# A change to a kernel

A Trainium2 kernel in raw Bass for eight cores. Each change is traced through the code before it is run; then its result is given, and at the end why.

## The inputs

From the reference program:

~~~python
D_MODEL = 1024
BATCH = 1
SEQ = 1024
DEPTH = 1
HEAD_DIM = D_MODEL // 16
ATTN_HEADS = 8
ATTN_KV_HEADS = 2
ATTN_GROUP = ATTN_HEADS // ATTN_KV_HEADS
ATTN_WIDTH = ATTN_HEADS * HEAD_DIM
KV_WIDTH = ATTN_KV_HEADS * HEAD_DIM
WINDOW = 128
BLOCK = 128
ROPE_THETA = 10000.0
POOL_WINDOWS = (2, 4, 8, 16)
POOL_GROUPS = 4
POOL_WIDTH = D_MODEL - ATTN_WIDTH
POOL_CH = POOL_WIDTH // POOL_GROUPS
MIX_WIDTH = ATTN_WIDTH + POOL_WIDTH
IN_WIDTH = ATTN_WIDTH + 2 * KV_WIDTH + POOL_WIDTH
PEER_HEADS = 8
PEER_N_KEYS = 128
PEER_N_EXPERTS = PEER_N_KEYS * PEER_N_KEYS
PEER_TOPK = 16
PEER_QDIM = 256
PEER_HALF = PEER_QDIM // 2
PEER_CHUNK = 128
DEEPNORM_ALPHA = (2.0 * DEPTH) ** 0.25
DEEPNORM_BETA = (8.0 * DEPTH) ** -0.25
LN_EPS = 1e-5
kernel_name = "hybrid_swa_sink_pool_peer_deepnorm_adaln"
_drawn_inputs = setup_inputs
def setup_inputs(seed: int = 0) -> dict:
    key = jax.random.key(seed)
    ks = jax.random.split(key, 20)
    def nrm(k, shape, s):
        return jax.random.normal(k, shape, jnp.float32) * s
    col_scale = jnp.concatenate([
        jnp.ones((ATTN_WIDTH + KV_WIDTH,), jnp.float32),
        jnp.full((KV_WIDTH + POOL_WIDTH,), DEEPNORM_BETA, jnp.float32)])
    return {
        "x": nrm(ks[0], (BATCH, SEQ, D_MODEL), 1.0),
        "c": nrm(ks[1], (BATCH, D_MODEL), 1.0),
        "w_ada": nrm(ks[2], (DEPTH, D_MODEL, 6 * D_MODEL), 0.1 * D_MODEL ** -0.5),
        "b_ada": nrm(ks[3], (DEPTH, 6 * D_MODEL), 0.02),
        "w_in": nrm(ks[4], (DEPTH, D_MODEL, IN_WIDTH), D_MODEL ** -0.5) * col_scale,
        "attn_sinks": nrm(ks[5], (DEPTH, ATTN_HEADS), 1.0),
        "w_pool": nrm(ks[6], (DEPTH, POOL_GROUPS, POOL_CH, POOL_CH), POOL_CH ** -0.5),
        "pool_scale": 1.0 + nrm(ks[7], (DEPTH, POOL_WIDTH), 0.02),
        "w_out": nrm(ks[8], (DEPTH, MIX_WIDTH, D_MODEL), DEEPNORM_BETA * MIX_WIDTH ** -0.5),
        "ln1_g": 1.0 + nrm(ks[9], (DEPTH, D_MODEL), 0.02),
        "ln1_b": nrm(ks[10], (DEPTH, D_MODEL), 0.02),
        "w_pq": nrm(ks[11], (DEPTH, D_MODEL, PEER_HEADS * PEER_QDIM), D_MODEL ** -0.5),
        "peer_k1": nrm(ks[12], (DEPTH, PEER_N_KEYS, PEER_HALF), PEER_HALF ** -0.5),
        "peer_k2": nrm(ks[13], (DEPTH, PEER_N_KEYS, PEER_HALF), PEER_HALF ** -0.5),
        "peer_u": nrm(ks[14], (DEPTH, PEER_N_EXPERTS, D_MODEL), D_MODEL ** -0.5),
        "peer_v": nrm(ks[15], (DEPTH, PEER_N_EXPERTS, D_MODEL), DEEPNORM_BETA),
        "ln2_g": 1.0 + nrm(ks[16], (DEPTH, D_MODEL), 0.02),
        "ln2_b": nrm(ks[17], (DEPTH, D_MODEL), 0.02),
    }
def setup_inputs(seed=0):
    import zlib
    import numpy as np
    out = dict(_drawn_inputs(seed))
    spreads = {}
    factors = {'attn_sinks': 8.0, 'pool_scale': 3.447, 'ln2_g': 2.86, 'ln2_b': 2.874}
    for name, (base, spread) in spreads.items():
        noise = np.random.default_rng([zlib.crc32(name.encode()), seed]).standard_normal(out[name].shape)
        drawn = base * np.exp(spread * noise) if base else spread * noise
        out[name] = __import__('jax').numpy.asarray(drawn.astype(out[name].dtype))
    for name, factor in factors.items():
        out[name] = (out[name] * factor).astype(out[name].dtype)
    return out
~~~

## The kernel

This version passes the check below. Parts that the changes do not touch are left out, as marked.

~~~python
from contextlib import ExitStack
import concourse.bass as bass
from concourse import mybir
ALU = mybir.AluOpType
ACT = mybir.ActivationFunctionType
AX = mybir.AxisListType
F32 = mybir.dt.float32
U32 = mybir.dt.uint32
CORES = 8
P = 128
D = 1024
DC = D // P
NB = 512
HD = 64
HALF = HD // 2
HEADS, KV_HEADS = 8, 2
QW, KVW = HEADS * HD, KV_HEADS * HD
ROTATED = HEADS + KV_HEADS
POOLS = (2, 4, 8, 16)
PG = len(POOLS)
PW = D - QW
QKV_W = QW + 2 * KVW
IN_W = QKV_W + PW
PEER_HEADS, KEYS, TOPK = 8, 128, 16
HALF_Q = 128
STEPS = PEER_HEADS * TOPK
FIRST = 2
ALPHA = 2.0 ** 0.25
EPS = 1e-5
NEG = -1e30
LOWEST = -3.0e38
RECTS = ((0, 2, 16), (2, 5, 5), (5, 8, 2), (8, 16, 1))
CAND = sum((a1 - a0) * w for a0, a1, w in RECTS)
SHIFT1, SCALE1, GATE1, SHIFT2, SCALE2, GATE2 = range(6)
KIND_ORDER = (SCALE1, SHIFT1, GATE1, SCALE2, SHIFT2, GATE2)
PIECE_J = 2
PIECES = DC // PIECE_J
ROWS = ("ln1_g", "ln1_b", "ln2_g", "ln2_b", GATE1, SCALE2, SHIFT2, GATE2)
ROW = {name: n for n, name in enumerate(ROWS)}
C_IDENT = 0
C_COUNT = C_IDENT + P
C_WIDTH = C_COUNT + CAND
M_MASK = 0
M_BAND = M_MASK + 2 * P
M_COS = M_BAND + PG * 2 * P
M_SIN = M_COS + 2 * HALF
M_WIDTH = M_SIN + 2 * HALF
PREV, OWN = 0, 1
OUT_PARTS = (slice(0, 5 * P), slice(5 * P, D))
SLOT = 2 * D
TILE = P // 2
PAIRED = 120
FOLD_AT = PAIRED + 4
HOT = 16
PER_SLOT = 2
HOT_SLOTS = HOT // PER_SLOT
RING = 15
NORM_AT = 105
UP, PICK, DOWN, MOD = "up", "pick", "down", "modulation"
UP_AFTER = (7, 7, 13, 19, 23, 29, 33, 39)
DOWN_AFTER = tuple(k | 1 for k in range(103, 103 + 2 * HOT_SLOTS, 2))
MOD_AFTER = (59, 65, 71, 77)
GATE_AT = MOD_AFTER[-1] + 3
EARLY_ROUTES, SECOND_ROUTE = 2, 3
ROUTE_AFTER = dict(zip(range(EARLY_ROUTES, PEER_HEADS), (8, 16, 24, 32, 40, 48)))
SOFT_AFTER = {21: (2, 3), 37: (4, 5), 52: (6, 7)}
SHARE_AFTER = {23: (2, 3), 39: (4, 5), 54: (6, 7)}
HALVES_AFTER, TURN_AT, SPREAD_FROM = 54, 55, 57
PAIRS_BY_QUERY = {7: 4}
PICKS_BY_QUERY = 2 * sum(PAIRS_BY_QUERY.values())
SOFT_BY_QUERY = {3: 0}
GELU_AT = UP_AFTER[-1] + 3
ORDERS = (0, 24)
MIXED_FROM = 2
H2_AT = (17,)
INDEX_AT = {11: (2, 3, 0), 19: (3, 2, 1), 27: (4, 3, 2), 35: (5, 2, 3), 43: (6, 2, 3), 51: (7, 2, 3)}
GATES_AT = {25: (2, 3, 2), 41: (4, 2, 3), 55: (6, 3, 4)}
BATCH, GROUP = 4, 32
BATCHES, GROUPS, PER_GROUP = P // BATCH, P // GROUP, GROUP // BATCH
ROW_BUFS = 4
WEIGHT_LAG = 3
COLD = float(KEYS * KEYS)
def ring_order():
    order = [(UP, n) for n, k in enumerate(UP_AFTER) if k < 0]
    for k in range(STEPS):
        order.append((PICK, k))
        order += [(UP, n) for n, after in enumerate(UP_AFTER) if after == k]
        order += [(DOWN, n) for n, after in enumerate(DOWN_AFTER) if after == k]
        order += [(MOD, n) for n, after in enumerate(MOD_AFTER) if after == k]
    return order
ORDER = ring_order()
TURN = {event: n for n, event in enumerate(ORDER)}
def spread_after(b):
    return SPREAD_FROM + 1 * b // 1
def order_of(k):
    return (k // 2 + 1) % len(ORDERS) if k >= MIXED_FROM * TOPK else 0
def arrived(turn):
    return 16 * sum({PICK: 1, MOD: 0}.get(ORDER[n][0], PER_SLOT) for n in range(turn % RING, turn + 1, RING))
def on_vector(kind, n):
    return kind in (SCALE1, SHIFT1, GATE1, SCALE2) or (kind == SHIFT2 and n < PIECES - 1)
def pieces_used(kind, n):
    order = [(k, m) for k in KIND_ORDER for m in range(PIECES) if on_vector(k, m) == on_vector(kind, n)]
    return order.index((kind, n)) + 1
def of_block(tensor, a):
    return tensor.rearrange("p (x a y) -> p x a y", a=4, y=8)[:, :, a, :]
def of_order(tensor, n):
    return tensor.rearrange("p (b f) -> p b f", f=2 * len(ORDERS))[:, :, 2 * (n - 1):2 * n]
def of_mixed(tensor):
    return tensor.rearrange("p (b f) -> p b f", f=2 * len(ORDERS))[:, :, 0:2 * (len(ORDERS) - 1)]
class Chain:
    def __init__(self, eng, sem):
        self.eng, self.sem, self.n = eng, sem, 0
    def step(self, ins):
        ins.then_inc(self.sem, 1)
        self.n += 1
    def wait(self):
        self.eng.wait_ge(self.sem, self.n)
    def link(self, ins):
        self.step(ins)
        self.wait()
def build(nc, d):
    with ExitStack() as ctx:
        sb = lambda n, s, t=F32: ctx.enter_context(nc.sbuf_tensor(n, s, t))
        sem = lambda n: ctx.enter_context(nc.semaphore(n))
        spare = sb("spare", [P, SLOT])
        early, win = sb("early", [P, 4 * SLOT]), sb("w_in_then_mix_then_wpq", [P, 5 * SLOT])
        wout, wada = sb("w_out_then_wpq", [P, 4 * SLOT]), sb("w_ada_pieces", [P, PIECES, PIECE_J, D])
# ... lines 128 to 135 left out
        ada_slot = [wada[:, n, :, :].rearrange("p j n -> p (j n)") for n in range(PIECES)]
        wpq = [s.rearrange("p (j n) -> p j n", j=DC) for s in (*ada_slot[0:3], *in_slot)]
        slots = [ada_slot[3], early[:, 3 * SLOT:4 * SLOT], *out_slot[0:2], spare[:, :], *ada_slot[0:3], *out_slot[2:4], *in_slot]
        hot_w = early[:, 0:HOT * P].rearrange("p (c t) -> p c t", c=HOT)
        uT = early[:, HOT * P:HOT * P + 2 * D].rearrange("p (b j e) -> p b j e", b=2, j=DC)
        one_col = early[:, HOT * P:HOT * P + 2 * GROUP * HOT].rearrange("p (b t c) -> p b t c", b=2, t=GROUP)
        ln2 = early[:, HOT * P:HOT * P + 2 * D].rearrange("p (a n) -> p a n", a=2)
        one_row = early[:, HOT * P + 2 * GROUP * HOT:HOT * P + 2 * GROUP * HOT + ROW_BUFS * BATCH * P].rearrange("p (b t e) -> p b t e", b=ROW_BUFS, t=BATCH)
        h2_last = early[:, 3 * SLOT - D:3 * SLOT]
        at = [0]
        def mix_buffer(width):
            at[0] += width
            return win[:, at[0] - width:at[0]]
        s_all = mix_buffer(HEADS * 2 * P).rearrange("p (h k) -> p h k", h=HEADS)
        rot_a, rot_b, qk = (mix_buffer((ROTATED + KV_HEADS) * HD) for _ in range(3))
        qT = mix_buffer(QW).rearrange("p (j t) -> p j t", t=P)
        kT = mix_buffer(2 * P).rearrange("p (b t) -> p b t", b=2)
        pin = mix_buffer(2 * PW).rearrange("p (b n) -> p b n", b=2)
        at[0] = DC * QKV_W
# ... lines 155 to 159 left out
        ident, count = const[:, C_IDENT:C_IDENT + P], const[:, C_COUNT:C_COUNT + CAND]
# ... lines 161 to 176 left out
        hid, act_u, weight, diag = sb("hid", [P, STEPS]), sb("act_u", [P, STEPS]), sb("weight", [P, STEPS]), sb("diag", [P, 4, P])
# ... lines 178 to 182 left out
        turn_keys, square, key_of_rank, before = (z[:, n * P:(n + 1) * P] for n in range(4))
# ... lines 184 to 194 left out
        ps = ctx.enter_context(nc.psum_tensor("ps", [P, 8 * NB], F32))
        bank = lambda b, n=1: ps[:, b * NB:(b + n) * NB]
# ... lines 197 to 214 left out
        gate_done, gate_ready, scale2_done, shift2_done = sem("gate_done"), sem("gate_ready"), sem("scale2_done"), sem("shift2_done")
        out_done, var_ready, rstd_ready, h2_ready = sem("out_done"), sem("var_ready"), sem("rstd_ready"), sem("h2_ready")
        h2_turned, h2T_ready, x1_ready = sem("h2_turned"), sem("h2T_ready"), sem("x1_ready")
        q_done, qT_ready, key_scores_done, score_ready = sem("q_done"), sem("qT_ready"), sem("key_scores_done"), sem("score_ready")
        top_ready, soft_done, route_ready, gates_ready = sem("top_ready"), sem("soft_done"), sem("route_ready"), sem("gates_ready")
        hid_ready, gelu_done, weight_ready, diag_ready = sem("hid_ready"), sem("gelu_done"), sem("weight_ready"), sem("diag_ready")
        by_pick_taken = sem("by_pick_taken")
        late_row_copied = sem("late_row_copied")
        spare_clear = sem("spare_clear")
        order_ready, h2_turn_done, h2_moved = sem("order_ready"), sem("h2_turn_done"), sem("h2_moved")
        index_turned, index_moved, index_ready = sem("index_turned"), sem("index_moved"), sem("index_ready")
        gates_turned, gates_moved = sem("gates_turned"), sem("gates_moved")
        gate2_in = [sem(f"gate2_in{n}") for n in range(PIECES)]
        slot_free, out_ready = sem("slot_free"), sem("out_ready")
        square_ready, norms_done, rank_ready, hot_keys_done, up_ready = sem("square_ready"), sem("norms_done"), sem("rank_ready"), sem("hot_keys_done"), sem("up_ready")
        u_turned, uT_ready, hot_hid_done, hot_gelu_done = sem("u_turned"), sem("uT_ready"), sem("hot_hid_done"), sem("hot_gelu_done")
        halves_ready, by_pick_turned, row_ones_ready = sem("halves_ready"), sem("by_pick_turned"), sem("row_ones_ready")
        spread_done, hot_w_ready, down_ready = sem("spread_done"), sem("hot_w_ready"), sem("down_ready")
        tile_ready, paired_copied = sem("tile_ready"), sem("paired_copied")
# ... lines 234 to 236 left out
        def _(sp):
            def load_kind(kind, first=0, end=PIECES):
                for n in range(first, end):
                    if kind != KIND_ORDER[0]:
                        before = KIND_ORDER[KIND_ORDER.index(kind) - 1]
                        sp.wait_ge(ada_by_dve if on_vector(before, n) else ada_by_pe, pieces_used(before, n))
                    sp.dma_start(wada[:, n, :, :], d["w_ada"][kind, n]).then_inc(ada_in[n], 16)
            sp.dma_start(c_col[:, :], d["c"]).then_inc(c_in, 16)
# ... lines 245 to 268 left out
            for n in range(PIECES):
                turn = TURN[MOD, n]
                sp.wait_ge(slot_free, turn - RING + 1)
                sp.dma_start(slots[turn % RING].rearrange("p (j n) -> p j n", j=PIECE_J), d["w_ada"][GATE2, n]).then_inc(gate2_in[n], 16)
            for n, cols in enumerate(OUT_PARTS):
                sp.wait_ge(out_ready, n + 1)
# ... lines 275 to 277 left out
        def _(pool):
# ... lines 279 to 290 left out
            def root(n):
                pool.wait_ge(var_ready, n + 1)
                nc.gpsimd.tensor_tensor(rstd[:, n, 0:1], rstd[:, n, 1:2], power[:, :], ALU.pow).then_inc(rstd_ready, 1)
            by_half = d["uv"].rearrange("e (a n) -> (e a) n", a=2)
            def slot_of(turn):
# ... lines 296 to 307 left out
                else:
                    pool.wait_ge(slot_free, turn - RING + 1)
                return turn % RING
            def gather_hot(turn, n, index):
                slot = slot_of(turn)
                for c in range(PER_SLOT):
                    pool.indirect_dma_start(slots[slot][:, c * D:(c + 1) * D], None, by_half,
                                            bass.IndirectOffsetOnAxis(ap=index[:, n * PER_SLOT + c:n * PER_SLOT + c + 1], axis=0),
                                            bounds_check=2 * KEYS * KEYS - 1, oob_is_err=False).then_inc(uv_in[slot], 16)
            def gather_pick(turn, k):
                h = k // TOPK
# ... lines 319 to 351 left out
        def _(act):
# ... lines 353 to 357 left out
            def norm_row(n):
                act.wait_ge(row_done, n + 1)
                copy(ln1[:, n, :], bank(4 + 2 * n, 2)).then_inc(row_copied, 1)
# ... lines 361 to 398 left out
            def set_order(dst, src):
                for a in range(4):
                    last = copy(of_block(dst, a), of_block(src, 3 - a))
                last.then_inc(order_ready, 1)
# ... lines 403 to 408 left out
            def copy_query(h):
                act.wait_ge(q_done, h + 1)
                if h >= 2:
                    act.wait_ge(key_scores_done, h - 1)
                copy(peer_qT[:, h % 2, :, :], bank(2 + h % 2)[:, 0:2 * P].rearrange("p (a t) -> p a t", a=2)).then_inc(qT_ready, 1)
            def copy_score(h):
                act.wait_ge(key_scores_done, h + 1)
                copy(score[:, h, :, :], bank(h % 2)[:, 0:2 * KEYS].rearrange("p (a k) -> p a k", a=2)).then_inc(score_ready, 1)
            def softmax(h):
                act.wait_ge(top_ready, h + 1)
                nc.scalar.activation(soft[:, h, :], soft[:, h, :], ACT.Exp, accum_out=soft_sum[:, h, 0:1]).then_inc(soft_done, 1)
            def weights(k):
                act.wait_ge(hid_ready, k + 1)
                nc.scalar.activation(act_u[:, k:k + 1], hid[:, k:k + 1], ACT.Gelu).then_inc(gelu_done, 1)
                act.wait_ge(gelu_done, k + 1)
                if k % TOPK == 0:
                    act.wait_ge(gates_ready, k // TOPK + 1)
                    if k >= MIXED_FROM * TOPK:
                        act.wait_ge(gates_moved, k // TOPK // 2)
                gate_k = (mixed_gates if order_of(k) else gates)[:, k:k + 1]
                copy(weight[:, k:k + 1], act_u[:, k:k + 1], gate_k).then_inc(weight_ready, 1)
                act.wait_ge(weight_ready, k + 1)
                behind = 8 if k < PAIRED else 4
                if k >= behind:
                    act.wait_ge(slot_free, TURN[PICK, k - behind] + 1)
                if k < PAIRED:
                    copy(tile_diag[:, k % 8, :], tile_orders[order_of(k)], weight[:, k:k + 1]).then_inc(diag_ready, 1)
                else:
                    copy(diag[:, k % 4, :], ident_orders[order_of(k)], weight[:, k:k + 1]).then_inc(diag_ready, 1)
            def move_h2(n):
                act.wait_ge(h2_turn_done, n + 1)
                copy(h2_orders[n + 1], bank(0, 2)).then_inc(h2_moved, 1)
            def move_index(h, b, _):
                act.wait_ge(index_turned, h - MIXED_FROM + 1)
                copy(of_mixed(mixed_f[:, h, :]), of_mixed(bank(b)[:, 0:TOPK])).then_inc(index_moved, 1)
            def move_gates(h, b, _):
                act.wait_ge(gates_turned, h // 2)
                copy(of_mixed(mixed_gates[:, h * TOPK:(h + 2) * TOPK]), of_mixed(bank(b)[:, 2 * TOPK:4 * TOPK])).then_inc(gates_moved, 1)
            def turned_rows(c):
                act.wait_ge(u_turned, c + 1)
                if c >= 2:
                    act.wait_ge(hot_hid_done, c - 1)
                copy(uT[:, c % 2, :, :], bank(0, 2).rearrange("p (j e) -> p j e", j=DC)).then_inc(uT_ready, 1)
            def late_norm_row(n):
                act.wait_ge(row_done, 3 + n)
                copy(ln2[:, n, :], bank(0, 2)).then_inc(late_row_copied, 1)
            def hot_gelu(g):
                act.wait_ge(hot_hid_done, 4 * g + 4)
                nc.scalar.activation(hot_w[:, 4 * g:4 * g + 4, :], bank(2 + g % 2).rearrange("p (c t) -> p c t", c=4), ACT.Gelu).then_inc(hot_gelu_done, 1)
# ... lines 458 to 475 left out
            for what, n in ORDER:
# ... lines 477 to 481 left out
                elif what == PICK:
# ... lines 483 to 500 left out
                    if n == PAIRED + 1:
                        act.wait_ge(slot_free, TURN[PICK, PAIRED - 1] + 1)
                        for half in range(2):
                            copy(paired[:, half * D:(half + 1) * D], bank(4 + 2 * half, 2)).then_inc(paired_copied, 1)
        @block.tensor
        def _(pe):
            mm = nc.tensor.matmul
            def bias_row(b, half, row, start):
                return mm(bank(b + half), pick_row[:, row, :], rows[:, half * NB:(half + 1) * NB], start=start, stop=True)
            def add_piece(b, kind, n, start, stop):
                pe.wait_ge(ada_in[n], 16 * (KIND_ORDER.index(kind) + 1))
                for j in range(PIECE_J):
                    for half in range(2):
                        last = mm(bank(b + half), c_rep[:, n * PIECE_J + j, :], wada[:, n, j, half * NB:(half + 1) * NB],
                                  start=(start and j == 0), stop=(stop and j == PIECE_J - 1))
                last.then_inc(ada_by_pe, 1)
            def summed_rows(b, kind, acc, pieces=PIECES):
                pe.wait_ge(ada_by_dve, pieces_used(kind, pieces - 1))
                for half in range(2):
                    last = mm(bank(b + half), ones[:, :], acc[:, half * NB:(half + 1) * NB], start=(pieces == PIECES), stop=True)
                return last
            pe.wait_ge(set_up, 2)
            pe.wait_ge(rep_ready, 2)
            def norm_row(n):
                for half in range(2):
                    last = bias_row(4 + 2 * n if n < 2 else 0, half, n, True)
                last.then_inc(row_done, 1)
# ... lines 528 to 539 left out
            def project(j0, j1, w, *parts):
                for j in range(j0, j1):
                    for b, block_of, src, width in parts:
                        last = mm(bank(b)[:, 0:width], hT[:, j, block_of * P:(block_of + 1) * P], w[:, j, src:src + width],
                                  start=(j == 0), stop=(j == DC - 1))
                return last
# ... lines 546 to 557 left out
            nc.tensor.transpose(bank(3)[:, 0:P], qk[:, QW + KVW:QW + 2 * KVW], ident)
            nc.tensor.transpose(bank(3)[:, P:2 * P], qk[:, QW:QW + KVW], ident).then_inc(qk_turned, 1)
            project(DC - 2, DC, w_pin, (2, OWN, 0, PW)).then_inc(pool_in_done, 1)
            pe.wait_ge(qkT_ready, 1)
# ... lines 562 to 568 left out
            def turn_probs(n):
                pe.wait_ge(probs_ready, n // 2 + 1)
                if n >= 2:
                    pe.wait_ge(pT_ready, n - 1)
                for i in range(4):
                    hd, b = 2 * n + i // 2, i % 2
                    last = nc.tensor.transpose(bank(2 + n % 2)[:, i * P:(i + 1) * P], s_all[:, hd, b * P:(b + 1) * P], ident)
                last.then_inc(pT_done, 1)
# ... lines 577 to 591 left out
            def project_out(js, start):
                for j in js:
                    for half in range(2):
                        last = mm(bank(half), mixT[:, j, :], w_out[:, j, half * NB:(half + 1) * NB], start=(start and j == js[0]), stop=(not start and j == js[-1]))
                return last
# ... lines 597 to 606 left out
            pe.wait_ge(square_ready, 1)
            mm(bank(2)[:, 0:KEYS], ones[:, :], square, start=True, stop=True).then_inc(norms_done, 1)
            project_out(range(4, DC), True)
            pe.wait_ge(x_ready, 1)
            summed_rows(6, GATE1, acc_c).then_inc(gate_done, 1)
            pe.wait_ge(mixa_ready, 1)
            project_out(range(4), False).then_inc(out_done, 1)
            summed_rows(4, SCALE2, acc_d).then_inc(scale2_done, 1)
            pe.wait_ge(rank_ready, 1)
            mm(bank(2)[:, KEYS:KEYS + HOT], turn_keys, key_of_rank[:, 0:HOT], start=True, stop=True).then_inc(hot_keys_done, 1)
            pe.wait_ge(gate_ready, 1)
            add_piece(6, SHIFT2, PIECES - 1, True, False)
# ... lines 619 to 624 left out
            def queries(h):
                e = h % 2
                pe.wait_ge(wpq_in[h], 16)
                if h == 0:
                    pe.wait_ge(h2T_ready, 2)
                if h >= 2:
                    pe.wait_ge(qT_ready, h - 1)
                for a in range(2):
                    for j in range(DC):
                        last = mm(bank(2 + e)[:, a * P:(a + 1) * P], wpq[h][:, j, a * HALF_Q:(a + 1) * HALF_Q], h2T[:, j, :],
                                  start=(j == 0), stop=(j == DC - 1))
                last.then_inc(q_done, 1)
            def key_scores(h):
                e = h % 2
                pe.wait_ge(qT_ready, h + 1)
                if h >= 2:
                    pe.wait_ge(score_ready, h - 1)
                for a in range(2):
                    last = mm(bank(e)[:, a * KEYS:(a + 1) * KEYS], peer_qT[:, e, a, :], keysT[:, a, :], start=True, stop=True)
                last.then_inc(key_scores_done, 1)
            def add_half(k, half):
                slot = slots[TURN[PICK, k] % RING]
                return mm(bank(2 + half), diag[:, k % 4, :], slot[:, D + half * NB:D + (half + 1) * NB], start=False, stop=(k == STEPS - 1))
            def add_expert(k):
                pe.wait_ge(diag_ready, k + 1)
                add_half(k, 0)
                add_half(k, 1).then_inc(slot_free, 1)
            def add_pair(k):
                pe.wait_ge(diag_ready, k + 2)
                for half in range(2):
                    for c in range(2):
                        slot, cols = slots[TURN[PICK, k + c] % RING], slice(c * TILE, (c + 1) * TILE)
                        for r in range(2):
                            rows_r = slice(r * TILE, (r + 1) * TILE)
                            last = mm(bank(4 + 2 * r + half)[cols, :], tile_diag[rows_r, (k + c) % 8, :], slot[rows_r, D + half * NB:D + (half + 1) * NB],
                                      start=(k == 0), stop=(k == PAIRED - 2))
                        if half == 1:
                            last.then_inc(slot_free, 1)
            def fold_pairs():
                pe.wait_ge(paired_copied, 2)
                for half in range(2):
                    for r in range(2):
                        mm(bank(2 + half)[r * TILE:(r + 1) * TILE, :], ident_tile[:, :], paired[:, r * D + half * NB:r * D + (half + 1) * NB], start=False, stop=False)
            def turn_h2(m, k):
                pe.wait_ge(order_ready, 2)
                pe.wait_ge(uT_ready, PER_SLOT * sum(after < k for after in UP_AFTER))
                if m >= 1:
                    pe.wait_ge(h2_moved, m)
                for half in range(2):
                    cols = slice(half * NB, (half + 1) * NB)
                    last = mm(bank(half), ident_orders[m + 1], h2[:, cols], start=True, stop=True)
                last.then_inc(h2_turn_done, 1)
            def small_bank_free(k):
                pe.wait_ge(index_moved, sum(at < k for at in INDEX_AT))
                pe.wait_ge(gates_moved, sum(at < k for at in GATES_AT))
            def turn_index(k, h, b, gelus):
                pe.wait_ge(order_ready, 2)
                pe.wait_ge(route_ready, 2 * (h + 1))
                if gelus:
                    pe.wait_ge(hot_gelu_done, gelus)
                small_bank_free(k)
                if k in GATES_AT:
                    pe.wait_ge(gates_moved, sum(at <= k for at in GATES_AT))
                for n in range(1, len(ORDERS)):
                    last = mm(of_order(bank(b)[:, 0:TOPK], n), ident_orders[n], of_order(expert_f[:, h, :], n), start=True, stop=True)
                last.then_inc(index_turned, 1)
            def turn_gates(k, h, b, gelus):
                pe.wait_ge(gates_ready, h + 2)
                pe.wait_ge(hot_gelu_done, gelus)
                small_bank_free(k)
                for n in range(1, len(ORDERS)):
                    last = mm(of_order(bank(b)[:, 2 * TOPK:4 * TOPK], n), ident_orders[n], of_order(gates[:, h * TOPK:(h + 2) * TOPK], n), start=True, stop=True)
                last.then_inc(gates_turned, 1)
            def turn_rows(c):
# ... lines 699 to 701 left out
                turn = TURN[UP, c // PER_SLOT]
                pe.wait_ge(uv_in[turn % RING], arrived(turn))
                if c == 0:
                    pe.wait_ge(score_ready, PEER_HEADS)
# ... lines 706 to 711 left out
            def hot_hidden(c):
                pe.wait_ge(uT_ready, c + 1)
                if c % 4 == 0:
                    small_bank_free(UP_AFTER[min(c + 1, HOT - 1) // PER_SLOT] + 1)
                if c >= 8 and c % 4 == 0:
                    pe.wait_ge(hot_gelu_done, c // 4 - 1)
                for j in range(DC):
                    last = mm(bank(2 + c // 4 % 2)[:, (c % 4) * P:(c % 4 + 1) * P], uT[:, c % 2, j, :], h2T[:, j, :], start=(j == 0), stop=(j == DC - 1))
                    if c % PER_SLOT == 0 and j == 0:
                        last.then_inc(slot_free, 1)
                last.then_inc(hot_hid_done, 1)
            def turn_by_pick():
                pe.wait_ge(uT_ready, HOT)
                pe.wait_ge(h2_moved, len(H2_AT))
                pe.wait_ge(halves_ready, 1)
                for a, src in enumerate((half_f[:, 0, :], half_f[:, 1, :], shares)):
                    last = nc.tensor.transpose(bank(0)[:, a * P:(a + 1) * P], src, ident)
                last.then_inc(by_pick_turned, 1)
            def spread(b):
                g = b * BATCH // GROUP
                pe.wait_ge(row_ones_ready, b + 1)
                if b == 0:
                    pe.wait_ge(hot_gelu_done, HOT // 4)
                    small_bank_free(STEPS)
                if b % PER_GROUP == 0 and g >= 2:
                    pe.wait_ge(hot_w_ready, g - 1)
                for t in range(b * BATCH, (b + 1) * BATCH):
                    last = mm(bank(2 + g % 2)[:, (t % GROUP) * HOT:(t % GROUP + 1) * HOT], one_row[:, b % ROW_BUFS, t % BATCH, :], one_col[:, g % 2, t % GROUP, :],
                              start=True, stop=True)
                last.then_inc(spread_done, 1)
            def add_hot(n):
                turn = TURN[DOWN, n]
                if n == 0:
                    pe.wait_ge(hot_w_ready, GROUPS)
                pe.wait_ge(uv_in[turn % RING], arrived(turn))
                for c in range(n * PER_SLOT, (n + 1) * PER_SLOT):
                    v_rows = slots[turn % RING][:, (c % PER_SLOT) * D:(c % PER_SLOT + 1) * D]
                    for half in range(2):
                        last = mm(bank(2 + half), hot_w[:, c, :], v_rows[:, half * NB:(half + 1) * NB], start=(c == 0), stop=False)
                last.then_inc(slot_free, 1)
            def add_modulation(n):
                turn = TURN[MOD, n]
                if n == 0:
                    pe.wait_ge(by_pick_taken, 1)
                pe.wait_ge(gate2_in[n], 16)
                for j in range(PIECE_J):
                    for half in range(2):
                        last = mm(bank(half), c_rep[:, n * PIECE_J + j, :], slots[turn % RING][:, j * D + half * NB:j * D + (half + 1) * NB],
                                  start=(n == 0 and j == 0), stop=False)
                last.then_inc(slot_free, 1)
                if n == PIECES - 1:
                    bias_row(0, 0, ROW[GATE2], False)
                    bias_row(0, 1, ROW[GATE2], False).then_inc(gate_done, 1)
            pe.wait_ge(keys_in, 16)
            pe.wait_ge(up_ready, 1)
# ... lines 767 to 777 left out
            for what, n in ORDER[:-2]:
# ... lines 779 to 789 left out
                elif PICKS_BY_QUERY <= n < PAIRED and n % 2 == 1:
                    if n in H2_AT:
                        turn_h2(H2_AT.index(n), n)
                    if n in GATES_AT:
                        turn_gates(n, *GATES_AT[n])
                    if n in INDEX_AT:
                        turn_index(n, *INDEX_AT[n])
                    if n == TURN_AT:
                        turn_by_pick()
                    for b in range(BATCHES):
                        if spread_after(b) in (n - 2, n - 1):
                            spread(b)
                    add_pair(n - 1)
                    if n == NORM_AT:
                        pe.wait_ge(gate_ready, 2)
                        norm_row(2)
                    if n == NORM_AT + 4:
                        pe.wait_ge(late_row_copied, 1)
                        norm_row(3)
                elif n >= PAIRED:
                    add_expert(n)
                    if n == FOLD_AT:
                        fold_pairs()
            pe.wait_ge(diag_ready, STEPS - 1)
            add_half(STEPS - 2, 0)
            pe.wait_ge(diag_ready, STEPS)
            pe.wait_ge(last_v_in, 16)
            add_half(STEPS - 1, 0).then_inc(slot_free, 1)
            add_half(STEPS - 2, 1)
            add_half(STEPS - 1, 1).then_inc(slot_free, 1)
        @block.vector
        def _(dve):
            V = nc.vector
            chain = Chain(dve, dve_chain)
            dve.wait_ge(head_in, 32)
            V.tensor_tensor(ident_tile[:, :], ident[:, 0:TILE], ident[:, TILE:P], ALU.add).then_inc(tile_ready, 1)
            for lo in range(0, P, CAND):
                chain.step(V.tensor_scalar(iota_row[:, lo:min(lo + CAND, P)], count[:, 0:min(CAND, P - lo)], float(lo), None, ALU.add))
# ... lines 828 to 833 left out
            dve.wait_ge(silu_done, 1)
            def sum_chunks(kind, acc, j0=0, j1=DC, init=None):
                for j in range(j0, j1):
                    n, in_piece = j // PIECE_J, j % PIECE_J
# ... lines 838 to 863 left out
            for j in range(DC):
                V.tensor_scalar(hT[:, j, :], hT[:, j, :], mod_col[:, 0, j:j + 1], mod_col[:, 1, j:j + 1], ALU.mult, ALU.add).then_inc(hT_ready, 1)
            dve.wait_ge(mix_in, 64)
            dve.wait_ge(proj_done, 1)
# ... lines 868 to 882 left out
            def scores_and_max(r):
                hs = slice(4 * r, 4 * r + 4)
                dve.wait_ge(scores_done, r + 1)
                V.scalar_tensor_tensor(s_all[:, hs, :], bank(2 * r, 2).rearrange("p (n k) -> p n k", n=4), HD ** -0.5,
                                       mix_const[:, M_MASK:M_MASK + 2 * P].unsqueeze(1).to_broadcast([P, 4, 2 * P]), ALU.mult, ALU.add).then_inc(s_ready, 1)
                dve.wait_ge(s_ready, r + 1)
                chain.link(V.tensor_reduce(small[:, 0, hs], s_all[:, hs, :], AX.X, ALU.max))
                chain.link(V.tensor_tensor(small[:, 0, hs], small[:, 0, hs], sink[:, hs], ALU.max))
                V.tensor_tensor(small[:, 3, hs], sink[:, hs], small[:, 0, hs], ALU.subtract)
                V.tensor_scalar(small[:, 1, hs], small[:, 0, hs], -1.0, None, ALU.mult).then_inc(negm_ready, 1)
            def denominators(r):
                hs = slice(4 * r, 4 * r + 4)
                dve.wait_ge(exp_done, r + 1)
                chain.link(V.tensor_tensor(small[:, 0, hs], small[:, 2, hs], small[:, 3, hs], ALU.add))
                V.reciprocal(small[:, 4, hs], small[:, 0, hs]).then_inc(rden_ready, 1)
# ... lines 898 to 924 left out
            def norm_root(n):
                chain.wait()
                chain.link(V.bn_aggr(mv[:, n, :], stats[:, n, :, :]))
                V.tensor_scalar_add(rstd[:, n, 1:2], mv[:, n, 1:2], EPS).then_inc(var_ready, 1)
            def centred(dst, n, gain):
                return V.scalar_tensor_tensor(dst, z[:, :], mv[:, n, 0:1], gain, ALU.subtract, ALU.mult)
# ... lines 931 to 946 left out
            dve.wait_ge(rstd_ready, 1)
            V.scalar_tensor_tensor(h2[:, :], h2[:, :], rstd[:, 0, 0:1], fold[:, 1, :], ALU.mult, ALU.add).then_inc(h2_ready, 1)
            chain.link(centred(x[:, :], 0, ln1[:, 0, :]))
            V.scalar_tensor_tensor(x[:, :], x[:, :], rstd[:, 0, 0:1], ln1[:, 1, :], ALU.mult, ALU.add).then_inc(x1_ready, 1)
            def route_keys(h):
                dve.wait_ge(score_ready, h + 1)
# ... lines 953 to 973 left out
            def route_picks(h):
                chain.wait()
                chain.link(V.max(top[:, 0:8], cand[:, :]))
                V.max_index(pos_u[:, 0:8], top[:, 0:8], cand[:, :])
                chain.link(V.match_replace(cand_rest[:, :], top[:, 0:8], cand[:, :], LOWEST))
                chain.link(V.max(top[:, 8:16], cand_rest[:, :]))
                chain.step(V.max_index(pos_u[:, 8:16], top[:, 8:16], cand_rest[:, :]))
                V.tensor_scalar(soft[:, h, :], top[:, :], top[:, 0:1], None, ALU.subtract).then_inc(top_ready, 1)
                shape = [P, TOPK, HOT]
                chain.link(V.tensor_tensor(is_hot, keys_f[:, 1, :].unsqueeze(2).to_broadcast(shape), hot_key[:, :].unsqueeze(1).to_broadcast(shape), ALU.is_equal))
                chain.link(V.tensor_reduce(hot_flag[:, :], is_hot, AX.X, ALU.max))
                chain.link(V.scalar_tensor_tensor(keys_f[:, 1, :], hot_flag[:, :], COLD, keys_f[:, 1, :], ALU.mult, ALU.add))
                lo = 0
                for a0, a1, w in RECTS:
                    hi, shape = lo + (a1 - a0) * w, [P, a1 - a0, w]
                    V.scalar_tensor_tensor(cand_e[:, lo:hi].rearrange("p (a b) -> p a b", b=w), keys_f[:, 0, a0:a1].unsqueeze(2).to_broadcast(shape),
                                           float(KEYS), keys_f[:, 1, 0:w].unsqueeze(1).to_broadcast(shape), ALU.mult, ALU.add)
                    lo = hi
                chain.wait()
                chain.link(V.tensor_copy(pos_f[:, :], pos_u[:, :]))
                for k in range(TOPK):
                    last = V.scalar_tensor_tensor(picked[:, k, :], count, pos_f[:, k:k + 1], cand_e[:, :], ALU.is_equal, ALU.mult,
                                                  accum_out=expert_f[:, h, k:k + 1])
                    if k == FIRST - 1:
                        chain.link(last)
                        V.tensor_copy(expert_u[:, h * TOPK:h * TOPK + FIRST], expert_f[:, h, 0:FIRST]).then_inc(route_ready, 1)
                chain.link(last)
                if h == PEER_HEADS - 1:
                    for part in range(2):
                        V.tensor_scalar(last_u[:, part:part + 1], expert_f[:, h, TOPK - 1:TOPK], 2.0, float(part), ALU.mult, ALU.add)
                V.tensor_copy(expert_u[:, h * TOPK + FIRST:(h + 1) * TOPK], expert_f[:, h, FIRST:]).then_inc(route_ready, 1)
            def share(h):
                dve.wait_ge(soft_done, h + 1)
                ks = slice(h * TOPK, (h + 1) * TOPK)
                chain.link(V.reciprocal(soft_sum[:, h, 1:2], soft_sum[:, h, 0:1]))
                chain.link(V.tensor_scalar(shares[:, ks], soft[:, h, :], soft_sum[:, h, 1:2], None, ALU.mult))
                V.scalar_tensor_tensor(gates[:, ks], expert_f[:, h, :], COLD, shares[:, ks], ALU.is_lt, ALU.mult).then_inc(gates_ready, 1)
            def hidden(k):
                turn = TURN[PICK, k]
                dve.wait_ge(uv_in[turn % RING], arrived(turn))
                u = slots[turn % RING][:, 0:D]
                if k == MIXED_FROM * TOPK:
                    dve.wait_ge(h2_moved, len(H2_AT))
                V.scalar_tensor_tensor(u, u, 1.0, h2_orders[order_of(k)], ALU.mult, ALU.mult, accum_out=hid[:, k:k + 1]).then_inc(hid_ready, 1)
            def halves():
                dve.wait_ge(route_ready, 2 * PEER_HEADS)
                V.tensor_scalar(half_u[:, 0, :], expert_u[:, :], 7, KEYS - 1, ALU.logical_shift_right, ALU.bitwise_and)
                chain.link(V.tensor_scalar(half_u[:, 1, :], expert_u[:, :], KEYS - 1, None, ALU.bitwise_and))
                V.tensor_copy(half_f[:, :, :], half_u[:, :, :]).then_inc(halves_ready, 1)
            def take_by_pick():
                dve.wait_ge(by_pick_turned, 1)
                dve.wait_ge(hot_hid_done, HOT)
                V.tensor_copy(by_pick[:, :, :], bank(0)[:, 0:3 * P].rearrange("p (a t) -> p a t", a=3)).then_inc(by_pick_taken, 1)
                dve.wait_ge(by_pick_taken, 1)
            def row_ones(b):
                if b >= ROW_BUFS:
                    dve.wait_ge(spread_done, b - ROW_BUFS + 1)
                shape, ts = [P, BATCH, P], slice(b * BATCH, (b + 1) * BATCH)
                V.tensor_tensor(one_row[:, b % ROW_BUFS, :, :], by_pick[:, 0, ts].unsqueeze(2).to_broadcast(shape), iota_row[:, :].unsqueeze(1).to_broadcast(shape),
                                ALU.is_equal).then_inc(row_ones_ready, 1)
            def col_ones(g):
                if g >= 2:
                    dve.wait_ge(spread_done, (g - 1) * PER_GROUP)
                shape, ts = [P, GROUP, HOT], slice(g * GROUP, (g + 1) * GROUP)
                chain.link(V.tensor_tensor(one_col[:, g % 2, :, :], by_pick[:, 1, ts].unsqueeze(2).to_broadcast(shape), hot_key[:, :].unsqueeze(1).to_broadcast(shape),
                                           ALU.is_equal))
                chain.step(V.tensor_tensor(one_col[:, g % 2, :, :], one_col[:, g % 2, :, :], by_pick[:, 2, ts].unsqueeze(2).to_broadcast(shape), ALU.mult))
            def hot_weight(g):
                if g == 0:
                    dve.wait_ge(hot_gelu_done, HOT // 4)
                dve.wait_ge(spread_done, (g + 1) * PER_GROUP)
                w = hot_w[:, :, g * GROUP:(g + 1) * GROUP].rearrange("p c t -> p t c")
                V.tensor_tensor(w, w, bank(2 + g % 2)[:, 0:GROUP * HOT].rearrange("p (t c) -> p t c", t=GROUP), ALU.mult).then_inc(hot_w_ready, 1)
            def rows_to_load():
                dve.wait_ge(hot_w_ready, GROUPS)
                chain.link(V.tensor_reduce(hot_used[:, :], hot_w[:, :, :], AX.X, ALU.max, apply_absolute_value=True))
                chain.link(V.tensor_scalar(hot_used[:, :], hot_used[:, :], 0.0, 2 * COLD, ALU.is_equal, ALU.mult))
                V.tensor_tensor(down_u[:, :], hot_used[:, :], hot_row[:, :], ALU.add).then_inc(down_ready, 1)
            def route(h):
                route_keys(h)
                route_picks(h)
            route(0)
            route_keys(1)
            share(0)
            dve.wait_ge(h2_ready, 1)
            for k in range(STEPS):
                hidden(k)
                if k == SECOND_ROUTE:
                    route_picks(1)
                if k == SECOND_ROUTE + 2:
                    share(1)
                for h in range(EARLY_ROUTES, PEER_HEADS):
                    if k == ROUTE_AFTER[h]:
                        route_keys(h)
                    if k == ROUTE_AFTER[h] + 1:
                        route_picks(h)
                for h in SHARE_AFTER.get(k, ()):
# ... lines 1071 to 1088 left out
            for half in range(2):
                cols = slice(half * NB, (half + 1) * NB)
                dve.wait_ge(slot_free, len(ORDER) - 1 + half)
                chain.link(V.scalar_tensor_tensor(z[:, cols], gate[:, cols], 1.0, bank(2 + half), ALU.add, ALU.mult))
                chain.link(V.scalar_tensor_tensor(z[:, cols], x[:, cols], ALPHA, z[:, cols], ALU.mult, ALU.add))
# ... lines 1094 to 1097 left out
            for cols in OUT_PARTS:
                V.scalar_tensor_tensor(z[:, cols], z[:, cols], rstd[:, 1, 0:1], ln2[:, 1, cols], ALU.mult, ALU.add).then_inc(out_ready, 1)
def shape_constants(core):
    import numpy as np
# ... lines 1102 to 1123 left out
def kernel(x, c, w_ada, b_ada, w_in, attn_sinks, w_pool, pool_scale, w_out, ln1_g, ln1_b,
# ... lines 1125 to 1128 left out
    def by_chunk(w):
        return np.ascontiguousarray(w.reshape(DC, P, -1).transpose(1, 0, 2))
    def by_piece(w, pieces):
        return np.ascontiguousarray(w.reshape(pieces, DC // pieces, P, -1).transpose(0, 2, 1, 3))
# ... lines 1133 to 1151 left out
    for core in range(CORES):
# ... lines 1153 to 1155 left out
    d = {n: nc.dram_tensor(f"in_{n}_dram", a.shape, mybir.dt.from_np(a.dtype), kind="ExternalInput").ap() for n, a in maps[0].items()}
    d["out"] = nc.dram_tensor("out_dram", (P, D), F32, kind="ExternalOutput").ap()
# ... lines 1158 to 1161 left out
~~~

## The check

Each version is built for the chip and then run in the instruction-level simulator with its race detector on. The run must end, and the outputs must be finite and agree with the reference within bounds. A version can fail by a data race, a semaphore race, a deadlock, NaN or inf, wrong values, a read of memory that it has not written, or a refusal by the build. The simulator fills memory that was never written with NaN and refuses most reads of bytes that still belong to an earlier tile. The race detector takes semaphore waits and drains, with what follows from them, as order. Queue order serves between TensorE's matmuls and transposes, except in the row-tile case below; on another engine it does not order a compute instruction's write after an earlier compute instruction's read, whatever the distance. It also counts as data races, when nothing orders them, two engines on one PSUM bank and 32-partition quadrant, reads included; two matmuls from different row tiles of one tiling mode into one bank and quadrant; and two Pool instructions in which different Q7 cores both read or both write the same 16 partitions, the cores being counted from each operand's start partition. A wait on an engine's compute instruction covers its earlier compute instructions. Most reads of SBUF or PSUM bytes last written under another tensor's name are refused, padding included.

## Change 1, to the kernel above

~~~diff
--- before.py
+++ after.py
@@ -78,6 +78,7 @@
 BATCH, GROUP = 4, 32
 BATCHES, GROUPS, PER_GROUP = P // BATCH, P // GROUP, GROUP // BATCH
 ROW_BUFS = 4
+ON_VECTOR = (98, 102, 106, 110, 114, 118)
 WEIGHT_LAG = 3
 COLD = float(KEYS * KEYS)
 def ring_order():
@@ -94,6 +95,12 @@
     return SPREAD_FROM + 1 * b // 1
 def order_of(k):
     return (k // 2 + 1) % len(ORDERS) if k >= MIXED_FROM * TOPK else 0
+def by_vector(k):
+    return k - k % 2 in ON_VECTOR
+def diags(k):
+    return sum(not by_vector(n) for n in range(k))
+def sums(k):
+    return sum(by_vector(n) for n in range(k))
 def arrived(turn):
     return 16 * sum({PICK: 1, MOD: 0}.get(ORDER[n][0], PER_SLOT) for n in range(turn % RING, turn + 1, RING))
 def on_vector(kind, n):
@@ -142,6 +149,7 @@
         ln2 = early[:, HOT * P:HOT * P + 2 * D].rearrange("p (a n) -> p a n", a=2)
         one_row = early[:, HOT * P + 2 * GROUP * HOT:HOT * P + 2 * GROUP * HOT + ROW_BUFS * BATCH * P].rearrange("p (b t e) -> p b t e", b=ROW_BUFS, t=BATCH)
         h2_last = early[:, 3 * SLOT - D:3 * SLOT]
+        vector_sum = early[:, 3 * SLOT - 2 * D:3 * SLOT - D]
         at = [0]
         def mix_buffer(width):
             at[0] += width
@@ -221,6 +229,7 @@
         by_pick_taken = sem("by_pick_taken")
         late_row_copied = sem("late_row_copied")
         spare_clear = sem("spare_clear")
+        vector_sum_done = sem("vector_sum_done")
         order_ready, h2_turn_done, h2_moved = sem("order_ready"), sem("h2_turn_done"), sem("h2_moved")
         index_turned, index_moved, index_ready = sem("index_turned"), sem("index_moved"), sem("index_ready")
         gates_turned, gates_moved = sem("gates_turned"), sem("gates_moved")
@@ -427,6 +436,8 @@
                         act.wait_ge(gates_moved, k // TOPK // 2)
                 gate_k = (mixed_gates if order_of(k) else gates)[:, k:k + 1]
                 copy(weight[:, k:k + 1], act_u[:, k:k + 1], gate_k).then_inc(weight_ready, 1)
+                if by_vector(k):
+                    return
                 act.wait_ge(weight_ready, k + 1)
                 behind = 8 if k < PAIRED else 4
                 if k >= behind:
@@ -646,11 +657,19 @@
                 slot = slots[TURN[PICK, k] % RING]
                 return mm(bank(2 + half), diag[:, k % 4, :], slot[:, D + half * NB:D + (half + 1) * NB], start=False, stop=(k == STEPS - 1))
             def add_expert(k):
-                pe.wait_ge(diag_ready, k + 1)
-                add_half(k, 0)
+                pe.wait_ge(diag_ready, diags(k + 1))
+                freed = 2 if by_vector(k - 1) else 0
+                if freed:
+                    pe.wait_ge(vector_sum_done, sums(k))
+                first = add_half(k, 0)
+                if freed:
+                    first.then_inc(slot_free, freed)
                 add_half(k, 1).then_inc(slot_free, 1)
             def add_pair(k):
-                pe.wait_ge(diag_ready, k + 2)
+                pe.wait_ge(diag_ready, diags(k + 2))
+                freed = 2 if by_vector(k - 2) else 0
+                if freed:
+                    pe.wait_ge(vector_sum_done, sums(k))
                 for half in range(2):
                     for c in range(2):
                         slot, cols = slots[TURN[PICK, k + c] % RING], slice(c * TILE, (c + 1) * TILE)
@@ -660,9 +679,13 @@
                                       start=(k == 0), stop=(k == PAIRED - 2))
                         if half == 1:
                             last.then_inc(slot_free, 1)
+                        elif c == 0 and freed:
+                            last.then_inc(slot_free, freed)
             def fold_pairs():
                 pe.wait_ge(paired_copied, 2)
+                pe.wait_ge(vector_sum_done, sums(STEPS))
                 for half in range(2):
+                    mm(bank(2 + half), ident, vector_sum[:, half * NB:(half + 1) * NB], start=False, stop=False)
                     for r in range(2):
                         mm(bank(2 + half)[r * TILE:(r + 1) * TILE, :], ident_tile[:, :], paired[:, r * D + half * NB:r * D + (half + 1) * NB], start=False, stop=False)
             def turn_h2(m, k):
@@ -799,7 +822,8 @@
                     for b in range(BATCHES):
                         if spread_after(b) in (n - 2, n - 1):
                             spread(b)
-                    add_pair(n - 1)
+                    if not by_vector(n):
+                        add_pair(n - 1)
                     if n == NORM_AT:
                         pe.wait_ge(gate_ready, 2)
                         norm_row(2)
@@ -810,9 +834,9 @@
                     add_expert(n)
                     if n == FOLD_AT:
                         fold_pairs()
-            pe.wait_ge(diag_ready, STEPS - 1)
+            pe.wait_ge(diag_ready, diags(STEPS - 1))
             add_half(STEPS - 2, 0)
-            pe.wait_ge(diag_ready, STEPS)
+            pe.wait_ge(diag_ready, diags(STEPS))
             pe.wait_ge(last_v_in, 16)
             add_half(STEPS - 1, 0).then_inc(slot_free, 1)
             add_half(STEPS - 2, 1)
@@ -1015,6 +1039,14 @@
                 if k == MIXED_FROM * TOPK:
                     dve.wait_ge(h2_moved, len(H2_AT))
                 V.scalar_tensor_tensor(u, u, 1.0, h2_orders[order_of(k)], ALU.mult, ALU.mult, accum_out=hid[:, k:k + 1]).then_inc(hid_ready, 1)
+            def add_pick(k):
+                dve.wait_ge(weight_ready, k + 1)
+                v_row = slots[TURN[PICK, k] % RING][:, D:2 * D]
+                if k == ON_VECTOR[0]:
+                    V.tensor_scalar(vector_sum, v_row, weight[:, k:k + 1], None, ALU.mult).then_inc(vector_sum_done, 1)
+                else:
+                    dve.wait_ge(vector_sum_done, sums(k))
+                    V.scalar_tensor_tensor(vector_sum, v_row, weight[:, k:k + 1], vector_sum, ALU.mult, ALU.add).then_inc(vector_sum_done, 1)
             def halves():
                 dve.wait_ge(route_ready, 2 * PEER_HEADS)
                 V.tensor_scalar(half_u[:, 0, :], expert_u[:, :], 7, KEYS - 1, ALU.logical_shift_right, ALU.bitwise_and)
@@ -1058,6 +1090,8 @@
             dve.wait_ge(h2_ready, 1)
             for k in range(STEPS):
                 hidden(k)
+                if k >= 2 and by_vector(k - 2):
+                    add_pick(k - 2)
                 if k == SECOND_ROUTE:
                     route_picks(1)
                 if k == SECOND_ROUTE + 2:
~~~

### Trace

1. The hunks, in order.
- `ON_VECTOR`: six even picks, 98 to 118 by 4, so twelve picks with their odd partners.
- `by_vector`, `diags`, `sums`: host-side counts.
- `vector_sum`: a view of `early`, columns 4096 to 5119 (SLOT 2048, D 1024).
- `vector_sum_done`: a new semaphore.
- `weights`: returns after `weight_ready` for those picks, with no `tile_diag` and no `diag_ready`.
- `add_expert`, `add_pair`: wait for `diags(...)`. After a vector pair they also wait for `vector_sum_done` and add 2 to `slot_free`.
- `fold_pairs`: adds `vector_sum` into banks 2 and 3 through `ident`.
- The tensor loop skips `add_pair` for vector pairs, and the tail waits use `diags`.
- Vector gains `add_pick(k)`, called as `add_pick(k - 2)` after `hidden(k)`.

2. Token order of the moved picks. `order_of(98)` = (49+1)%2 = 0, `order_of(102)` = (51+1)%2 = 0 and `order_of(118)` = (59+1)%2 = 0, with odd partners alike. Every vector pick is therefore in the identity order, and a per-partition `weight[:, k:k+1]` times the V row lands on the right token. Values agree on this point.

3. Who else uses `early` 4096 to 5119? `hot_w` holds 0 to 2047. `uT` and `ln2` hold 2048 to 4095. `one_row` starts at 2048+1024 = 3072 and spans 4·4·128 = 2048, so it ends at 5119: its buffers 2 and 3 are exactly the new bytes. `h2_last` begins at 5120.

The last reader is `spread(31)`: `spread_after(31)` = 88, so it is issued at n=89, before `add_pair(88)`. The first write, `add_pick(98)`, waits for `weight_ready` 99. Before `weights(98)`, ScalarE ran `weights(97)`, which waits for `slot_free` of `TURN[PICK, 89]+1`, signalled by `add_pair(88)`, issued after `spread(31)`. TensorE matmuls complete in program order, as the Trainium skill's TensorE page states, so the spread reads precede the write. The tensor name is unchanged. The place of `paired` is in lines left out.

4. Operands of `add_pick`. `tensor_scalar` and `scalar_tensor_tensor` take fp32 SBUF inputs that start at partition 0, with a [P,1] scalar. The first call, k=98, overwrites, so nothing unwritten is read. k=99 waits for `sums(99)` = 1 and k=102 for `sums(102)` = 2. The read-after-write on the accumulator thus has a semaphore every time.

5. `diag_ready` counts. `diags(98)` = 98. At n=101, `add_pair(100)` waits for `diags(102)` = 100: picks 0 to 97 plus 100 and 101. The end is `diags(128)` = 116. The sequence is consistent. For `tile_diag` reuse, k=112 waits for pick 104, and k=110 and 111 write none.

6. `slot_free` on the first pair. Each turn is to raise `slot_free` by one in the order of `ORDER`, because the pool waits by turn number:
`pool.wait_ge(slot_free, turn - RING + 1)`.
Picks 98 and 99 are adjacent turns with nothing between them and 100. At n=99 nothing is issued. At n=101 `add_pair(100)` waits for `vector_sum_done` 2, adds 2 on its first column half, then 1 and 1. The four increments arrive in turn order.

7. `slot_free` on the second pair, 102 and 103. `DOWN_AFTER` is 103, 105, ..., 117, so a hot DOWN turn follows pick 103. With `TURN[PICK, 102]` = T: pick 103 is T+1, DOWN 0 is T+2, 104 is T+3, 105 is T+4, DOWN 1 is T+5.

Is the count still in turn order? Before pick 102 it is T. At n=103 `add_pair` is skipped. Next in `ORDER` is DOWN 0, and `add_hot(0)` ends with `last.then_inc(slot_free, 1)`. The branch that calls it lies in left-out lines, but a count by turn is only meaningful if DOWN 0 is signalled after 103 and before 104. So the count becomes T+1 through `add_hot(0)`, while the two increments standing for 102 and 103 come only later, in `add_pair(104)` with `sums(104)` = 4.

8. What does T+1 release? The turn that reuses the slot of pick 102 is T+15. Continuing: 106 T+6, 107 T+7, DOWN 2 T+8, 108 T+9, 109 T+10, DOWN 3 T+11, 110 T+12, 111 T+13, DOWN 4 T+14, 112 T+15. The gather of pick 112 waits for `slot_free` ≥ T+15-14 = T+1, which is exactly the value `add_hot(0)` produces. Its target is the U and V row of pick 102.

9. Does anything else order that gather after Vector's use of pick 102? `add_hot(0)` waits for `hot_w_ready` and for `uv_in` of DOWN 0. Before it, `add_pair(100)` waits for `diag_ready` 100, which leads back through `weights(101)` to `hid_ready` 102, that is `hidden(101)`. Neither `hidden(102)` nor `add_pick(102)` is included.

`add_pick(102)` runs after `hidden(104)` and reads `slots[T % 15][:, D:2 * D]`. The pool's preceding turn, T+14, waits only for T. Parts of `gather_pick` and `slot_of` are left out, but the printed `slot_free` wait is the one that guards reuse. The DMA write for pick 112 and Vector's read of pick 102's V row are unordered, and `hidden(102)` on the U half is too. The finding is a data race on a ring slot.

10. Does it recur? Pairs 106, 110 and 114 have DOWN 2, 4 and 6 behind them, with the same displacement. Pair 118 has none: `add_expert(120)` restores 2 since `by_vector(119)`, in order. `add_expert(121)` finds `by_vector(120)` false.

11. A side effect on `uv_in`. The gather of 112 increments the semaphore that `hidden(102)` waits on, without order after that wait. It comes from the same premature release.

12. Deadlock? `add_pair(104)` needs `add_pick(103)`, run after `hidden(105)`. The gather of 105 is turn T+4 and needs only `slot_free` T-10. ScalarE's wait at n=121 for `TURN[PICK, 119]+1` is now met only by `add_expert(120)`, which needs `weights(120)`. Whether that has been issued by then is in left-out lines, so the point stays open.

13. `fold_pairs` waits for `sums(128)` = 12 and adds `ident` times `vector_sum` with `start=False` into banks 2 and 3, already accumulated by `add_hot`. Legal, and the value is right.

14. Weighing. The release of pick 102's slot by `add_hot(0)` follows from printed counts on every schedule, and it is met at the gather of pick 112, ahead of the open point at n=121. The semaphore overlap is a companion of it. The forecast is that the race detector reports a DMA write into a ring slot against Vector's read of the same row.

Verdict before the run: it fails with a data race (chance of passing: 6 in 100).

### Result

The version failed with a data race.

~~~text
RaceCondition: Single-core race (core 0)
WRITE(w_out_then_wpq) without proper synchronization with prior op READ(w_out_then_wpq) which is DVE instruction #667, but this WRITE is only synchronized with DVE instructions through #663. The current op is SDMA packets on SWDGE queue 0 (qPoolDynamic) engines 0,1,2,3,4,5,6,7,8,9,10,11,12,13,14,15 (#141 on engine 0).
Prior Instruction I-4507 : DVE TensorScalarPtr wait:S[vector_sum_done]>=2 out=[dt.float32@early_set+4096:[[8192, 128], [1, 1024]]] in=[dt.float32@w_out_then_wpq_set+7168:[[8192, 128], [1, 1024]], dt.float32@weight_set+102:[[128, 128], [1, 1]], dt.float32@early_set+4096:[[8192, 128], [1, 1024]]] op0=AluOpType.mult reverse0=False op1=AluOpType.add reverse1=False apply_transpose=False is_tensor_scalar_addr=False is_scalar_tensor_tensor=True is_tensor_tensor_scan=False negate_second_output=False  update:S[vector_sum_done]++1
Current Instruction I-726 :  PL DMACopy out=[dt.float32@w_out_then_wpq_set+6144:[[8192, 128], [1, 2048]]] in=[dt.float32@in_uv_dram_set:[[2048, 16384], [1, 2048]], dt.uint32@mixed_expert_u_set+80:[[96, 128], [1, 1]], R[Pool_val_16383_724]] queue=qPoolDynamic mode=Copy oob_is_err=False cce_op=AluOpType.bypass single_packet=False ant_dge_precooked=False  update:S[uv_in9]+=16
~~~

## Trying a fix

Steps 7 to 9 found this fault: I-4507 is `add_pick(102)` (`weight` column 102), I-726 the gather of pick 112 (`mixed_expert_u` column 80, plus 32). Before `add_hot` signals, the vector pair's two counts must arrive; the same holds after 107, 111 and 115.

~~~diff
--- before.py
+++ after.py
@@ -511,5 +511,5 @@
                             late_norm_row(m)
                     if n == PAIRED + 1:
-                        act.wait_ge(slot_free, TURN[PICK, PAIRED - 1] + 1)
+                        act.wait_ge(slot_free, TURN[PICK, ON_VECTOR[-1]])
                         for half in range(2):
                             copy(paired[:, half * D:(half + 1) * D], bank(4 + 2 * half, 2)).then_inc(paired_copied, 1)
@@ -668,5 +668,5 @@
             def add_pair(k):
                 pe.wait_ge(diag_ready, diags(k + 2))
-                freed = 2 if by_vector(k - 2) else 0
+                freed = 2 if by_vector(k - 2) and k - 1 not in DOWN_AFTER else 0
                 if freed:
                     pe.wait_ge(vector_sum_done, sums(k))
@@ -677,5 +677,5 @@
                             rows_r = slice(r * TILE, (r + 1) * TILE)
                             last = mm(bank(4 + 2 * r + half)[cols, :], tile_diag[rows_r, (k + c) % 8, :], slot[rows_r, D + half * NB:D + (half + 1) * NB],
-                                      start=(k == 0), stop=(k == PAIRED - 2))
+                                      start=(k == 0), stop=(k == ON_VECTOR[-1] - 2))
                         if half == 1:
                             last.then_inc(slot_free, 1)
@@ -768,8 +768,13 @@
                     pe.wait_ge(hot_w_ready, GROUPS)
                 pe.wait_ge(uv_in[turn % RING], arrived(turn))
+                freed = 2 if by_vector(DOWN_AFTER[n]) else 0
+                if freed:
+                    pe.wait_ge(vector_sum_done, sums(DOWN_AFTER[n] + 1))
                 for c in range(n * PER_SLOT, (n + 1) * PER_SLOT):
                     v_rows = slots[turn % RING][:, (c % PER_SLOT) * D:(c % PER_SLOT + 1) * D]
                     for half in range(2):
                         last = mm(bank(2 + half), hot_w[:, c, :], v_rows[:, half * NB:(half + 1) * NB], start=(c == 0), stop=False)
+                        if freed and c == n * PER_SLOT and half == 0:
+                            last.then_inc(slot_free, freed)
                 last.then_inc(slot_free, 1)
             def add_modulation(n):
~~~

`add_hot` now waits for the vector sum and gives 2 before its own 1, so counts follow `ORDER` and the total stays. The last tensor pair is 116, so `stop` moves there, and the copy of `paired` waits for that pair and DOWN 7, not for pick 120: the open deadlock of step 12. The risks are a wait cycle through left-out ScalarE lines and the unseen place of `paired`. Both look small. Chance of passing: 80 in 100.

The patched version passed the check.

The run confirms that two counts given inside `add_hot`, behind the wait for `vector_sum_done`, close the race; the patched version was not run on a chip. It cures the fault and keeps all twelve picks. Given up is the overlap of four `add_hot` calls with Vector's sum. The `stop` hunk and the earlier wait before the copy into `paired`, whose place is left out, were not tested alone.

## Why change 1 failed

The deciding rule comes from the code: `slot_free` is a bare count and its waiters go by turn number, so for a turn whose slot is reused the count may reach the turn's number plus one only when that turn and all earlier ones are done with their slots. Before the change `add_pair(102)` gave the counts of 102 and 103 after its own reads, and ahead of DOWN 0.

A chip can be harmed: the DMA page of the Trainium skill says DMA engines do not wait on semaphores, so the new row can overwrite the one VectorE reads (not run).

The trace in hindsight. The forecast before the run was right, and steps 7 to 9 decided it. Step 9 omits the stronger wait, `vector_sum_done` 2, which step 6 had given.

Step 7 leaned on left-out lines for the call of `add_hot(0)`, and step 9 on parts of `gather_pick` and `slot_of`; the result bears both out. The recurrence in step 10 and the `uv_in` overlap in step 11 were not seen on their own. The patched version has neither, since `add_hot` now waits for the vector sums.

Step 12's doubt at n=121 stays unsettled for the failing version. The patched version keeps pair 118 on Vector but lets ScalarE wait there only for the count that `add_hot(7)` completes.

To carry over. When the release of some ring slots moves to another engine and one counting semaphore guards the whole ring, list every turn kind in issue order and check that nothing signals between the skipped turns and their deferred counts.
